# A change to a kernel

A Trainium2 kernel in raw Bass. Each change is traced through the code before it is run; then its result is given, and at the end why.

## The inputs

From the reference program:

~~~python
D_MODEL = 1024
BATCH = 1
SEQ = 512
DEPTH = 1
A_HEADS = 8
A_HEAD_DIM = 64
A_WIDTH = A_HEADS * A_HEAD_DIM
MOBA_BLOCK = 256
MOBA_TOPK = 3
MOBA_QCHUNK = 32
ROPE_THETA = 10000.0
B_HEADS = 4
B_HEAD_DIM = 128
B_WIDTH = B_HEADS * B_HEAD_DIM
MLSTM_CHUNK = 64
CONV_WIDTH = 4
D_FF = ((8 * D_MODEL + 3 * 256 - 1) // (3 * 256)) * 256
NORM_EPS = 1e-6
IN_SIZES = [A_WIDTH, A_WIDTH, A_WIDTH,
            2 * B_WIDTH,
            B_WIDTH, B_WIDTH,
            B_HEADS, B_HEADS,
            D_MODEL, D_MODEL]
IN_WIDTH = sum(IN_SIZES)
IN_SPLITS = [int(s) for s in np.cumsum(IN_SIZES)[:-1]]
CHUNK = 64
QBLK = 128
A_QBLK = CHUNK
HEAD_DIM = 64
A_DIM = A_HEADS * HEAD_DIM
IDX_HEADS = 8
IDX_DIM = 64
TOPK_MAX = 256
B_HEADS_2 = 8
B_DIM = B_HEADS_2 * HEAD_DIM
C_HEADS = 4
C_HEAD_DIM = 128
C_DIM = C_HEADS * C_HEAD_DIM
N_MEM = 256
N_BRANCH = 3
D_FF_2 = ((8 * D_MODEL // 3 + 255) // 256) * 256
REL_BUCKETS = 32
REL_MAX_DIST = 128
EPS = 1e-6
N_IN = sum(SPLIT_SIZES)
def setup_inputs(seed=0):
    out = dict(first_inputs(seed))
    for name, value in second_inputs(seed + 1).items():
        if name != "x":
            out[name + "_2"] = value
    return out
def setup_inputs(seed=0):
    import zlib
    import numpy as np
    out = dict(_drawn_inputs(seed))
    spreads = {}
    factors = {'b_igate': 64.0,
     'mlstm_norm_g': 3.429,
     'b_gate_2': 8.0,
     'g_mem_2': 8.0,
     'g_mix_post_2': 3.449,
     'g_ffn_pre_2': 3.342,
     'g_ffn_post_2': 16.196,
     'rel_bias_2': 4.226}
    for name, (base, spread) in spreads.items():
        noise = np.random.default_rng([zlib.crc32(name.encode()), seed]).standard_normal(out[name].shape)
        drawn = base * np.exp(spread * noise) if base else spread * noise
        out[name] = __import__('jax').numpy.asarray(drawn.astype(out[name].dtype))
    for name, factor in factors.items():
        out[name] = (out[name] * factor).astype(out[name].dtype)
    return out
~~~

## The kernel

This version passes the check below. Parts that the changes do not touch are left out, as marked.

~~~python
from contextlib import ExitStack, contextmanager
import numpy as np
import concourse.bass as bass
from concourse import mybir
from concourse.alu_op_type import AluOpType as ALU
F32 = mybir.dt.float32
F32R = mybir.dt.float32r
BF16 = mybir.dt.bfloat16
ACT = mybir.ActivationFunctionType
AX = mybir.AxisListType
P = 128
T = 512
QT = T // P
DM = 1024
KT = DM // P
MEM = 256
FF = 2816
FT = FF // P
NHA, DA = 8, 64
NHB, DB = 4, 128
# ... lines 21 to 25 left out
DENSE_SCALE = float(np.float32(DB ** -0.5))
IW_SCALE = float(np.float32(NHA ** -0.5))
R = 3
AHEAD = R - 1
# ... lines 30 to 36 stand in the diff
UNITS = 0
for _name, _n in STAGES:
    FIRST[_name] = UNITS
    UNITS += _n
VEC = {}
# ... lines 42 to 47 left out
TAB = {}
# ... lines 49 to 63 left out
    def step(self, ins):
        self.mark(ins)
        self.eng.wait_ge(self.sem, self.value())
# ... lines 67 to 78 left out
def build(nc, stream, xT, memT, vecs, tabs, relb, outT):
    with ExitStack() as ctx, ExitStack() as work:
# ... lines 81 to 92 left out
        w_hi = fixed("w_hi", [P, R, DM], F32R)
        w_lo = fixed("w_lo", [P, R, DM], F32R)
        u_hi = fixed("u_hi", [P, KT, T], F32R)
        o3 = at("o3", [P, KT, T], F32, place[0] - KT * T * 4)
        u_lo = fixed("u_lo", [P, KT, T], F32R)
        hT = fixed("hT", [P, KT, T], F32)
        mk = fixed("mk", [P, NHB, MEM], F32)
        mv = fixed("mv", [P, MEM // P, T], F32)
# ... lines 101 to 105 left out
        small = fixed("small", [P, 16], F32)
# ... lines 107 to 110 left out
        ones = kept[:, TAB["ones"]:TAB["ones"] + P]
        negtri = kept[:, TAB["negtri"]:TAB["negtri"] + P]
        negones = kept[:, TAB["negones"]:TAB["negones"] + P]
        before = kept[:, TAB["before"]:TAB["before"] + P]
        upto = kept[:, TAB["upto"]:TAB["upto"] + P]
        def ar(name, shape, dt, kib):
            return at(name, shape, dt, arena + int(kib * K))
        tmp = [ar(f"tmp{i}", [P, T], F32, 99 + 2 * i) for i in range(6)]
# ... lines 119 to 143 left out
        bq = ar("bq", [P, 4, T], F32, 0)
        bk = ar("bk", [P, 4, T], F32, 8)
        bv = ar("bv", [P, QT, T], F32, 16)
        y2b_hi = ar("y2b_hi", [P, 4, T], F32R, 0)
        y2b_lo = ar("y2b_lo", [P, 4, T], F32R, 8)
        aq = ar("aq", [P, 4, T], F32, 24)
        ak = ar("ak", [P, 4, T], F32, 32)
        av = ar("av", [P, QT, T], F32, 40)
        y2a_hi = ar("y2a_hi", [P, 4, T], F32R, 24)
        y2a_lo = ar("y2a_lo", [P, 4, T], F32R, 32)
        cq = ar("cq", [P, 4, T], F32, 48)
        y2c_hi = ar("y2c_hi", [P, 4, T], F32R, 48)
        y2c_lo = ar("y2c_lo", [P, 4, T], F32R, 56)
        iq = ar("iq", [P, 4, T], F32, 64)
# ... lines 158 to 165 left out
        bias = ar("bias", [P, NHA, T], F32, 83)
        st = [ar(f"st{i}", [P, T], F32, 64 + 2 * i) for i in range(4)]
        m2_hi = ar("m2_hi", [P, KT, T], F32R, 83)
# ... lines 169 to 174 stand in the diff
        buckets = ar("buckets", [32, 640], F32, 60)
        relb_in = ar("relb_in", [32, NHA], F32, 63)
        gvals = ar("gvals", [NHA, 640], F32, 64)
        ps = ctx.enter_context(nc.psum_tensor("ps", [P, 8, T], F32))
# ... lines 179 to 182 left out
        lo_ready = sem("lo_ready")
        w_used = sem("w_used")
        bank_free = [sem(f"bank_free{b}") for b in range(8)]
        loads = {n: sem(f"ld_{n}") for n in ("x", "mem", "vec", "kept", "masks", "rope", "bias_in", "g1", "g2", "bias", "ikdup")}
        dve_step = sem("dve_step")
        act_step = sem("act_step")
# ... lines 189 to 191 left out
        def named(n):
            if n not in nsem:
                nsem[n] = sem(n)
            return nsem[n]
# ... lines 196 to 199 left out
        def of_norm(name, kind, value):
            before_it = NORMS.index(name) * PER_NORM[kind] if kind in PER_NORM else SPLITS.index(name) * KT
            return named("norm_" + kind), before_it + value
        A_STEPS = [(h, t) for h in range(NHA) for t in range(QT)]
        C_STEPS = [(h, t) for h in range(NHB) for t in range(QT)]
# ... lines 205 to 239 left out
        def _(pool):
# ... lines 241 to 245 left out
            for t in range(UNITS // R * R, UNITS):
                pool.wait_ge(hi_ready, t + 1)
                pool.tensor_tensor(w_lo[:, t % R], w_raw[:, t % R], w_hi[:, t % R].bitcast(F32), ALU.subtract)\
                    .then_inc(lo_ready, 1)
        @block.tensor
        def _(pe):
            uses = [Tally(pe, bank_free[b]) for b in range(8)]
            mine = Tally(pe, pe_step)
            def acquire(b):
                v = uses[b].value()
                if not (isinstance(v, int) and v == 0):
                    pe.wait_ge(bank_free[b], v)
                uses[b].use()
            def split_mm(out, wh, wl, xh, xl, start, stop):
# ... lines 260 to 275 stand in the diff
                if q % 4 == 0:
                    pe.wait_ge(lo_ready, t + 1)
                    acquire(b)
                for k in range(2 * (q % 4), 2 * (q % 4) + 2):
                    c = slice(k * P, k * P + P)
                    m = split_mm(ps[:, b, :], w_hi[:, t % R, c], w_lo[:, t % R, c], u_hi[:, k], u_lo[:, k],
# ... lines 282 to 288 stand in the diff
                        if j == 0 and k2 == 0:
                            acquire(b)
                        k = 2 * j + k2
                        m = split_mm(ps[:, b, :], xh[:, k, i * P:i * P + P], xl[:, k, i * P:i * P + P],
                                     w_hi[:, t % R, k2 * T:k2 * T + T], w_lo[:, t % R, k2 * T:k2 * T + T],
                                     k == 0, k == KT - 1)
                m.then_inc(w_used, 1)
            def up_unit(t, slot, yh, yl, base=2):
                pe.wait_ge(lo_ready, t + 1)
                for n2 in range(2):
                    acquire(base + n2)
                    for k in range(4):
                        c = slice((4 * n2 + k) * P, (4 * n2 + k + 1) * P)
                        m = split_mm(ps[:, base + n2, :], w_hi[:, slot, c], w_lo[:, slot, c], yh[:, k], yl[:, k],
                                     k == 0, k == 3)
# ... lines 304 to 318 stand in the diff
                        for j in range(turn):
# ... lines 320 to 341 stand in the diff
                        def dyn(side, j=j):
# ... lines 343 to 348 stand in the diff
                pe.wait_ge(*of_norm(name, "acc", 1))
                pe.matmul(ps[:, 2, 0:n], ones, tmp_acc(name), start=True, stop=True).then_inc(named("norm_ms"), 1)
            def settle(banks):
# ... lines 352 to 358 stand in the diff
                settle([2, 3, 4, 5])
                for i in range(n + 4):
# ... lines 361 to 379 left out
                    if i < n:
# ... lines 381 to 383 left out
                        m = pe.matmul(ps[:, 2 + i % 2, 0:nk], head_q(h, t), head_k(h, nk), start=True, stop=not adds)
                        for j, (c0, c1, add) in enumerate(adds):
                            m = pe.matmul(ps[:, 2 + i % 2, c0:c1], identb[:, :], add, start=False,
# ... lines 387 to 393 stand in the diff
                return 6 + (h // 2) % 2, 64 * (h % 2), 64 * (h % 2) + 64
# ... lines 395 to 397 left out
                return lambda h, nk: x[64 * (h % 2):64 * (h % 2) + 64, h // 2, 0:nk]
# ... lines 399 to 404 stand in the diff
            acquire(5)
# ... lines 406 to 413 stand in the diff
            tokens("vb", [2, 3, 4, 5], u_hi, u_lo)
# ... lines 415 to 418 left out
            pe.wait_ge(loads["rope"], 64)
# ... lines 420 to 430 left out
            acquire(2)
            for t in range(QT):
# ... lines 433 to 438 stand in the diff
                  .then_inc(named("bc_negm"), 1)
                acquire(6)
# ... lines 441 to 443 left out
                for i in range(QT + 1):
# ... lines 445 to 452 left out
                    if i >= 1:
# ... lines 454 to 460 left out
                        pe.matmul(ps[:, 5, j * P:T], ones, x, start=j == 0, stop=j == QT - 1)\
# ... lines 462 to 472 stand in the diff
                [(consts, 3), (named("rope_done"), 8), (named("va_copied"), 4)], "gate1b")
# ... lines 474 to 478 left out
                up_unit(u + j, (u + j) % R, yh, yl, 2 * (j % 2))
# ... lines 480 to 487 stand in the diff
            tiles("iq", 4, u_hi, u_lo, ready=("n_mix2", "lo"))
            tiles("ikw", 1, u_hi, u_lo)
# ... lines 490 to 496 left out
            pe.wait_ge(loads["ikdup"], 16)
            for s, (t, h) in enumerate(I_STEPS):
                b = 2 + s % 4
                acquire(b)
# ... lines 501 to 524 stand in the diff
                    acquire(b)
                    r = slice(64 * (h % 2), 64 * (h % 2) + 64)
# ... lines 527 to 548 stand in the diff
                        acquire(bo)
# ... lines 550 to 568 left out
            with repeat(pe, 4, [(uses[b], 2) for b in range(4)]) as i:
                for j, kind in enumerate("ggbggc"):
                    t, slot = i * 6 + (u + j), (u + j) % R
                    if kind == "g":
                        tile_unit(t, slot, j % 3, u_hi, u_lo)
                    else:
                        up_unit(t, slot, *((y2b_hi, y2b_lo) if kind == "b" else (y2c_hi, y2c_lo)))
            tiles_loop("out2", 8, m2_hi, m2_lo, ready=named("m2_lo_done"))
# ... lines 577 to 584 stand in the diff
        def _(act):
            own = Tally(act, act_step)
# ... lines 587 to 590 left out
            def feed(t, slot, turn):
                act.wait_ge(landed[slot], 16 * turn + 16)
                if not (isinstance(t, int) and t < R):
                    act.wait_ge(w_used, t - (R - 1))
                act.activation(w_hi[:, slot], w_raw[:, slot], ACT.Copy).then_inc(hi_ready, 1)
            def feed_after(t):
                if t + AHEAD < UNITS:
                    feed(t + AHEAD, (t + AHEAD) % R, (t + AHEAD) // R)
# ... lines 599 to 601 left out
            def norm_act(name, src, n):
                for k in range(KT):
                    square(name, src, n, k)
                root(name, n)
            def square(name, src, n, k):
                if k == 0:
                    own.step(act.activation(tmp[2][:, 0:n], src(k), ACT.Square))
                    act.sem_inc(named("norm_sq"), 1)
                else:
                    if k >= 3:
                        act.wait_ge(*of_norm(name, "add", k - 2))
                    act.activation(tmp[k % 2][:, 0:n], src(k), ACT.Square).then_inc(named("norm_sq"), 1)
            def root(name, n):
                act.wait_ge(*of_norm(name, "ms", 1))
                own.step(act.activation(tmp[3][:, 0:n], ps[:, 2, 0:n], ACT.Ln, scale=1.0 / DM, bias=small[:, 8:9]))
                act.sem_inc(bank_free[2], 1)
# ... lines 618 to 625 stand in the diff
                    feed_after(t)
                    act.wait_ge(w_used, t + 1)
                    b = (j + off) % 2
                    own.step(act.activation(dst(j), ps[:, b, 0:cols], func, scale=scale))
                    act.sem_inc(bank_free[b], 1)
                    act.sem_inc(named(name + "_copied"), 1)
            def token_copies(name, banks, dst):
                for j in range(4):
                    feed_after(FIRST[name] + j)
                act.wait_ge(w_used, FIRST[name] + 4)
                for i, b in enumerate(banks):
                    own.step(act.activation(dst[:, i], ps[:, b, :], ACT.Copy))
                    act.sem_inc(bank_free[b], 1)
                    act.sem_inc(named(name + "_copied"), 1)
# ... lines 640 to 655 left out
            def softmax_act(name, steps, keys, biased, opens_after, yhi, between=None):
                n = len(steps)
                for i in range(n + 5):
                    if between and i % 4 == 0 and i < n:
                        feed_after(FIRST[between] + i // 4)
                    s = i - 2
                    if 0 <= s < n:
                        nk = keys[steps[s][1]]
                        act.wait_ge(named(name + "_t"), s + 1)
                        if s >= 2:
                            act.wait_ge(named(name + "_av"), s - 1)
                        act.activation(probsT[s % 2][:, 0:nk], ps[:, 4 + s % 2, 0:nk], ACT.Copy)\
                           .then_inc(named(name + "_pt"), 1)
                    if i < n:
                        nk = keys[steps[i][1]]
                        c = i % 4
                        act.wait_ge(named(name + "_nb"), i + 1)
                        act.activation(probs[c][:, 0:nk], probs[c][:, 0:nk] if biased else ps[:, 2 + i % 2, 0:nk],
                                       ACT.Exp, bias=small[:, c:c + 1], scale=-1.0 if biased else 1.0,
                                       accum_out=small[:, 4 + c:5 + c]).then_inc(named(name + "_p"), 1)
                    s = i - 5
                    if s >= 0 and opens_after(*steps[s]) is not None:
                        y, b = opens_after(*steps[s])
                        act.wait_ge(named(name + "_av"), s + 1)
                        act.activation(yhi[:, y], ps[:, b, :], ACT.Copy).then_inc(named(name + "_yhi"), 1)
            def pair_end(h, t):
                return (h // 2, 6 + (h // 2) % 2) if h % 2 == 1 and t == QT - 1 else None
            def head_end(h, t):
# ... lines 684 to 688 left out
            act.wait_ge(loads["mem"], 16)
            norm_act("n_mem", lambda k: mem_in[:, k], MEM)
            norm_hi("n_mem", um_hi, MEM)
            act.wait_ge(loads["kept"], 16)
            act.wait_ge(loads["masks"], 16)
# ... lines 694 to 711 stand in the diff
            t = FIRST["gif"]
            feed_after(t)
            act.wait_ge(w_used, t + 1)
            own.step(act.activation(rows[:, 0, :], ps[0:4, 0, :], ACT.Copy))
            own.step(act.activation(rows[:, 1, :], ps[32:36, 0, :], ACT.Copy))
            act.sem_inc(bank_free[0], 1)
            act.sem_inc(named("rows_in"), 1)
            for j in range(8):
                t = FIRST["qkb"] + j
                feed_after(t)
                if j == 0:
                    act.wait_ge(named("rows_abs"), 1)
                    own.step(act.activation(rows[:, 2, :], rows[:, 2, :], ACT.Exp))
                    act.activation(rows[:, 2, :], rows[:, 2, :], ACT.Ln, bias=1.0).then_inc(named("rows_ln"), 1)
# ... lines 726 to 739 left out
            for j in range(8):
# ... lines 741 to 747 left out
                own.step(act.activation(tmp[j % 2][:, :], ps[:, j % 2, :], ACT.Copy,
                                        scale=DA ** -0.5 if j < 4 else 1.0))
# ... lines 750 to 756 left out
            for h in range(NHB):
# ... lines 758 to 761 left out
                act.sem_inc(bank_free[6], 1)
                for i in range(QT):
# ... lines 764 to 766 left out
                    if i % 3 == 0:
                        feed_after(FIRST["gate1a"] + 2 * h + i // 3)
# ... lines 769 to 776 stand in the diff
            act.wait_ge(named("yb_done"), 4)
            softmax_act("moba", A_STEPS, KEYS, False, pair_end, ya_hi, "gate1b")
# ... lines 779 to 788 left out
            def merge_act():
                u = FIRST["up2a"]
                sigmoids()
                for j in range(4):
                    feed_after(u + j)
                    for k in (2 * j, 2 * j + 1):
                        act.wait_ge(named("gate2a_copied"), k + 1)
                        act.activation(g2a[:, k], g2a[:, k], ACT.Sigmoid,
                                       bias=vec[:, VEC["bg"] + k:VEC["bg"] + k + 1]).then_inc(named("gate2a"), 1)
# ... lines 798 to 860 left out
            act.dma_start(bias[:, :, :], bass.AP(g_rep.tensor, 127, [[NHA * 640 - 1, P], [640, NHA], [1, T]]))\
               .then_inc(loads["bias"], 16)
# ... lines 863 to 865 left out
            act.wait_ge(w_used, t + 1)
            own.step(act.activation(ik[0:64, :], ps[0:64, 0, :], ACT.Copy))
            act.dma_start(ik[64:128, :], ik[0:64, :]).then_inc(loads["ikdup"], 16)
            own.step(act.activation(iwt[:, :], ps[64:64 + NHA, 0, :], ACT.Copy))
            act.sem_inc(bank_free[0], 1)
            act.sem_inc(named("iwt_done"), 1)
            act.sem_inc(named("iq_copied"), 1)
            act.wait_ge(named("iw_ps"), 1)
# ... lines 874 to 880 stand in the diff
                own.step(act.activation(tmp[2 + s % 2][:, 0:KEYS[t]], ps[:, 2 + s % 4, 0:KEYS[t]], ACT.Relu,
# ... lines 882 to 898 stand in the diff
                                            scale=DA ** -0.5 if q < 4 else 1.0))
                    act.sem_inc(bank_free[b], 1)
# ... lines 901 to 903 left out
                if s < n:
# ... lines 905 to 907 left out
                    own.step(act.activation(st[0][:, 0:w], st[0][:, 0:w], ACT.Exp))
# ... lines 909 to 916 stand in the diff
                    if j >= 2:
                        act.wait_ge(named("sb_av"), j - 1)
# ... lines 919 to 926 stand in the diff
                        act.activation(y2b_hi[:, h // 2], ps[:, pair_bank(h), :], ACT.Copy).then_inc(named("sb_yhi"), 1)
# ... lines 928 to 942 left out
        def _(dve):
            own = Tally(dve, dve_step)
# ... lines 945 to 955 left out
            def norm_split(name, gain, src, n, hi, lo):
                dve.wait_ge(*of_norm(name, "rs", 1))
                def low(k):
                    dve.wait_ge(*of_norm(name, "hi", k + 1))
                    step(dve.tensor_tensor(lo[:, k], tmp[4 + k % 2][:, 0:n], hi[:, k].bitcast(F32), ALU.subtract))
                    dve.sem_inc(named("norm_lo"), 1)
                for k in range(KT):
                    step(dve.scalar_tensor_tensor(out=tmp[4 + k % 2][:, 0:n], in0=src(k), scalar=v(gain, k),
                                                  in1=tmp[3][:, 0:n], op0=ALU.mult, op1=ALU.mult))
                    dve.sem_inc(named("norm_u"), 1)
# ... lines 966 to 981 stand in the diff
                        c = i % 4
                        src = ps[:, 2 + i % 2, 0:nk]
                        nb = small[:, c:c + 1]
                        dve.wait_ge(named(name + "_s"), i + 1)
                        if i >= 4:
                            dve.wait_ge(named(name + "_t"), i - 3)
                        if biased:
                            m = dve.tensor_tensor_reduce(probs[c][:, 0:nk], src, bias[:, h, T - nk:T], -1.0, 3.0e38,
                                                         ALU.add, ALU.min, nb)
                        else:
                            m = dve.tensor_reduce(nb, src, AX.X, ALU.max, negate=True)
                        m.then_inc(named(name + "_nb"), 1)
                    s = i - 1
                    if 0 <= s < n:
                        c, nk = s % 4, keys[steps[s][1]]
                        dve.wait_ge(named(name + "_p"), s + 1)
                        step(dve.reciprocal(small[:, 9 + c:10 + c], small[:, 4 + c:5 + c]))
                        dve.tensor_scalar(probs[c][:, 0:nk], probs[c][:, 0:nk], small[:, 9 + c:10 + c], None,
                                          ALU.mult).then_inc(named(name + "_pn"), 1)
                    s = i - 6
                    if s >= 0 and opens_after(*steps[s]) is not None:
                        y, b = opens_after(*steps[s])
                        dve.wait_ge(named(name + "_yhi"), y + 1)
                        step(dve.tensor_tensor(ylo[:, y], ps[:, b, :], yhi[:, y].bitcast(F32), ALU.subtract))
                        dve.sem_inc(bank_free[b], 1)
                        dve.sem_inc(named(name + "_y"), 1)
            def pair_end(h, t):
                return (h // 2, pair_bank(h)) if h % 2 == 1 and t == QT - 1 else None
            def head_end(h, t):
# ... lines 1011 to 1017 left out
            dve.sem_inc(named("n_mem_done"), 1)
# ... lines 1019 to 1135 left out
            def merge_dve():
# ... lines 1137 to 1144 left out
                made = Tally(dve, named("merge2_ge"))
                dve.sem_inc(named("merge2_gused"), 2)
                with repeat(dve, 4, [(own, 12), (made, 4)]) as i:
                    for br in range(2):
                        made.use()
                        made.use()
                        dve.wait_ge(named("merge2_ge"), made.value())
                        dve.wait_ge(w_used, i * 6 + (u + 3 * br + 3))
                        for g in range(2):
                            acc = tmp[2 + g][:, :].unsqueeze(1)
                            step(dve.tensor_tensor(tmp[4][:, :], ps[:, 2 + g, :], tmp[g][:, :], ALU.mult))
                            dve.sem_inc(bank_free[2 + g], 1)
                            before_it = g2a[:, bass.ds(i * 2 + g, 1)] if br == 0 else acc
                            step(dve.tensor_tensor(acc, before_it, tmp[4][:, :].unsqueeze(1), ALU.add))
                            dve.sem_inc(named("merge2_gused"), 1)
# ... lines 1160 to 1166 stand in the diff
                dve.sem_inc(bank_free[j % 2], 1)
# ... lines 1168 to 1172 left out
            def ffn_dve(name):
                u, per = FIRST[name], 2 * R
                made = Tally(dve, named(name + "_e"))
                dve.sem_inc(named(name + "_eused"), 1)
                def pair(t, k):
                    made.use()
                    dve.wait_ge(named(name + "_e"), made.value())
# ... lines 1180 to 1234 left out
            for t in range(1, QT):
# ... lines 1236 to 1239 left out
                    step(dve.match_replace(w, top8[:, :], w, TAKEN))
# ... lines 1241 to 1253 stand in the diff
                    z = ps[:, 2 + s % 4, 0:w]
# ... lines 1255 to 1263 stand in the diff
                    dve.sem_inc(named("sb_abs"), 1)
                    dve.wait_ge(named("sb_ln"), s + 1)
                    step(dve.tensor_tensor(sp[:, 0:w], sp[:, 0:w], st[1][:, 0:w], ALU.add))
# ... lines 1267 to 1281 stand in the diff
                        dve.wait_ge(named("sb_yhi"), y + 1)
                        step(dve.tensor_tensor(y2b_lo[:, y], ps[:, pair_bank(h), :], y2b_hi[:, y].bitcast(F32),
                                               ALU.subtract))
                        dve.sem_inc(bank_free[pair_bank(h)], 1)
                        dve.sem_inc(named("sb_y"), 1)
            dve.wait_ge(loads["bias"], 16)
            softmax_dve("dsa", A_STEPS, KEYS, True, pair_end, y2a_hi, y2a_lo, "gate2a", lambda k: g2a[:, k])
            merge_dve()
            for j in range(KT):
                dve.wait_ge(w_used, FIRST["out2"] + j + 1)
                step(dve.tensor_copy(o2[:, j], ps[:, j % 2, :]))
                dve.sem_inc(bank_free[j % 2], 1)
# ... lines 1294 to 1348 left out
        both = np.stack([k_tiles(w[:, :FF]), k_tiles(w[:, FF:])], 1)
        return both.reshape(2 * FT, P, DM)
    s = {
        "mk": [k_tiles(cols(kv, 0, 512))], "mv": [k_pairs(cols(kv, 512, 512))],
        "gif": [k_tiles(padded((0, cols(w1, 3584, 4)), (32, cols(w1, 3588, 4))))],
# ... lines 1354 to 1360 left out
        "iq": [k_tiles(cols(w2, 1536, 512))], "ikw": [k_tiles(padded((0, cols(w2, 2048, 72))))],
        "cq": [k_tiles(cols(w2, 3656, 512))], "bv": [k_pairs(cols(w2, 3144, 512))],
        "bq": [k_tiles(cols(w2, 2120, 512))], "bk": [k_tiles(cols(w2, 2632, 512))],
        "av": [k_pairs(cols(w2, 1024, 512))], "aq": [k_tiles(cols(w2, 0, 512))],
        "ak": [k_tiles(cols(w2, 512, 512))],
# ... lines 1366 to 1443 left out
~~~

## The check

Each version is built for the chip and then run in the instruction-level simulator with its race detector on. The run must end, and the outputs must be finite and agree with the reference within bounds. A version can fail by a data race, a semaphore race, a deadlock, NaN or inf, wrong values, a read of memory that it has not written, or a refusal by the build. The simulator fills memory that was never written with NaN and refuses most reads of bytes that still belong to an earlier tile.

## Change 1, to the kernel above

~~~diff
--- before.py
+++ after.py
@@ -30,7 +30,7 @@
 STAGES = [
     ("mk", 4), ("mv", 4), ("gif", 1), ("qkb", 8), ("vb", 4), ("ob", 4), ("va", 4), ("qa", 4), ("ka", 4),
     ("gate1a", 8), ("gate1b", 8), ("up1", 8), ("out1", 8), ("ffn1", 44), ("down1a", 11), ("down1b", 11),
-    ("iq", 4), ("ikw", 1), ("cq", 4), ("bv", 4), ("bq", 4), ("bk", 4), ("av", 4), ("aq", 4), ("ak", 4),
+    ("iq", 4), ("ikw", 1), ("cq", 4), ("bv", 4), ("av", 4), ("bq", 4), ("bk", 4), ("aq", 4), ("ak", 4),
     ("gate2a", 8), ("up2a", 4), ("merge2", 24), ("out2", 8), ("ffn2", 44), ("down2a", 11), ("down2b", 11),
 ]
 FIRST = {}
@@ -169,6 +169,8 @@
         m2_lo = ar("m2_lo", [P, KT, T], F32R, 64)
         g2a = ar("g2a", [P, KT, T], F32, 64)
         o2 = ar("o2", [P, KT, T], F32, 0)
+        soft = [st[2], st[3], tmp[4], tmp[5]]
+        sums = [tmp[2], tmp[3], ar("sum2", [P, T], F32, 74), ar("sum3", [P, T], F32, 76)]
         zero_l = ar("zero_l", [P, P], BF16, 72)
         zero_r = ar("zero_r", [P, T], BF16, 73)
         tab_in = ar("tab_in", [P, 2 * P], F32, 96)
@@ -260,16 +262,27 @@
                 pe.matmul(out, wh, xh, start=start, stop=False)
                 pe.matmul(out, wh, xl, start=False, stop=False)
                 return pe.matmul(out, wl, xh, start=False, stop=stop)
-            def tile_unit(t, slot, b, xh, xl, n=T, ready=None):
+            def tile_unit(t, slot, b, xh, xl, n=T):
                 pe.wait_ge(lo_ready, t + 1)
                 acquire(b)
                 for k in range(KT):
-                    if ready is not None:
-                        pe.wait_ge(*(of_norm(*ready, k + 1) if isinstance(ready, tuple) else (ready, k + 1)))
                     c = slice(k * P, k * P + P)
                     m = split_mm(ps[:, b, 0:n], w_hi[:, slot, c], w_lo[:, slot, c], xh[:, k], xl[:, k],
                                  k == 0, k == KT - 1)
                 m.then_inc(w_used, 1)
+            def two_units(t, xh, xl, n, ready):
+                pe.wait_ge(lo_ready, t + 2)
+                acquire(0)
+                acquire(1)
+                for k in range(KT):
+                    pe.wait_ge(*(of_norm(*ready, k + 1) if isinstance(ready, tuple) else (ready, k + 1)))
+                    c = slice(k * P, k * P + P)
+                    for j in range(2):
+                        slot = (t + j) % R
+                        m = split_mm(ps[:, j, 0:n], w_hi[:, slot, c], w_lo[:, slot, c], xh[:, k], xl[:, k],
+                                     k == 0, k == KT - 1)
+                        if k == KT - 1:
+                            m.then_inc(w_used, 1)
             def quarter(name, q, off=0):
                 t = FIRST[name] + q // 4
                 b = (q // 4 + off) % 2
@@ -282,7 +295,7 @@
                                  k == 0, k == KT - 1)
                 if q % 4 == 3:
                     m.then_inc(w_used, 1)
-            def token_unit(t, j, banks, xh, xl, ready=None):
+            def token_unit(t, j, banks, xh, xl):
                 pe.wait_ge(lo_ready, t + 1)
                 for k2 in range(2):
                     for i, b in enumerate(banks):
@@ -304,15 +317,18 @@
                 m.then_inc(w_used, 1)
             def tiles(name, n, xh, xl, cols=T, ready=None):
                 u = FIRST[name]
-                for j in range(n):
-                    tile_unit(u + j, (u + j) % R, j % 2, xh, xl, cols, ready if j == 0 else None)
+                if ready:
+                    two_units(u, xh, xl, cols, ready)
+                for j in range(2 if ready else 0, n):
+                    tile_unit(u + j, (u + j) % R, j % 2, xh, xl, cols)
             def tokens(name, banks, xh, xl):
                 for j in range(4):
                     token_unit(FIRST[name] + j, j, banks, xh, xl)
-            def tiles_loop(name, n, xh, xl, ready=None):
+            def tiles_loop(name, n, xh, xl, ready):
                 u, turn = FIRST[name], 2 * R
-                for j in range(turn):
-                    tile_unit(u + j, (u + j) % R, j % 2, xh, xl, T, ready if j == 0 else None)
+                two_units(u, xh, xl, T, ready)
+                for j in range(2, turn):
+                    tile_unit(u + j, (u + j) % R, j % 2, xh, xl)
                 turns = n // turn
                 if turns > 1:
                     with repeat(pe, turns - 1, [(uses[0], turn // 2), (uses[1], turn // 2)]) as i:
@@ -320,22 +336,26 @@
                             tile_unit(i * turn + (u + turn + j), (u + j) % R, j % 2, xh, xl)
                 for j in range(turns * turn, n):
                     tile_unit(u + j, (u + j) % R, j % 2, xh, xl)
-            def down(name, banks):
+            def down(name, banks, made=None):
                 u = FIRST[name]
                 def unit(t, slot, xh, xl, first=False, last=False):
                     pe.wait_ge(lo_ready, t + 1)
-                    for k2 in range(2):
-                        for n, b in enumerate(banks):
-                            if first and k2 == 0:
-                                acquire(b)
-                            c = slice(k2 * T + n * P, k2 * T + n * P + P)
-                            m = split_mm(ps[:, b, :], w_hi[:, slot, c], w_lo[:, slot, c], xh(k2), xl(k2),
-                                         first and k2 == 0, last and k2 == 1)
-                            if last and k2 == 1 and n < 3:
-                                m.then_inc(named(name), 1)
+                    order = [(n, k2) for n in range(4) for k2 in range(2)] if last else \
+                        [(n, k2) for k2 in range(2) for n in range(4)]
+                    for n, k2 in order:
+                        b = banks[n]
+                        if first and k2 == 0:
+                            acquire(b)
+                        c = slice(k2 * T + n * P, k2 * T + n * P + P)
+                        m = split_mm(ps[:, b, :], w_hi[:, slot, c], w_lo[:, slot, c], xh(k2), xl(k2),
+                                     first and k2 == 0, last and k2 == 1)
+                        if last and k2 == 1 and n < 3:
+                            m.then_inc(named(name), 1)
                     m.then_inc(w_used, 1)
                 def sides(k):
                     return (lambda k2: a_hi[:, k + k2]), (lambda k2: a_lo[:, k + k2])
+                if made:
+                    pe.wait_ge(made, FT - 2)
                 unit(u, u % R, *sides(0), first=True)
                 with pe.Fori(0, 3) as i:
                     for j in range(R):
@@ -343,6 +363,8 @@
                             return lambda k2: side[:, bass.ds(i * (2 * R) + (2 * (1 + j) + k2), 1)]\
                                 .rearrange("p a n -> p (a n)")
                         unit(i * R + (u + 1 + j), (u + 1 + j) % R, dyn(a_hi), dyn(a_lo))
+                if made:
+                    pe.wait_ge(made, FT)
                 unit(u + 10, (u + 10) % R, *sides(20), last=True)
             def norm(name, n):
                 acquire(2)
@@ -352,7 +374,7 @@
                 for b in banks:
                     if uses[b].value():
                         pe.wait_ge(bank_free[b], uses[b].value())
-            def softmax_attention(name, steps, head_q, head_k, keys, values, extra, out_of, opens, ready, between=None):
+            def softmax_attention(name, steps, head_q, head_k, keys, values, extra, out_of, opens, ready, between=None, off=0):
                 n = len(steps)
                 for s, v in ready:
                     pe.wait_ge(s, v)
@@ -387,7 +409,7 @@
                                           stop=j == len(adds) - 1)
                         m.then_inc(named(name + "_s"), 1)
                         if between:
-                            quarter(between, i)
+                            quarter(between, i, off)
             def tmp_acc(name):
                 return tmp[2][:, 0:MEM] if name == "n_mem" else tmp[2][:, :]
             def pair_rows(h):
@@ -399,6 +421,7 @@
             pe.wait_ge(loads["kept"], 16)
             norm("n_mem", MEM)
             tiles("mk", 4, um_hi, um_lo, MEM, ready=("n_mem", "lo"))
+            norm("n_mix", T)
             tokens("mv", [2, 3], um_hi, um_lo)
             pe.wait_ge(loads["bias_in"], 32)
             acquire(4)
@@ -406,8 +429,8 @@
             pe.matmul(ps[0:NHA, 4, 0:320], relb_in[:, :], buckets[:, 0:320], start=True, stop=True)
             pe.matmul(ps[0:NHA, 5, 0:320], relb_in[:, :], buckets[:, 320:640], start=True, stop=True)\
               .then_inc(named("g_ps"), 1)
-            norm("n_mix", T)
-            tiles("gif", 1, u_hi, u_lo, ready=("n_mix", "lo"))
+            pe.wait_ge(*of_norm("n_mix", "lo", KT))
+            tiles("gif", 1, u_hi, u_lo)
             u = FIRST["qkb"]
             for j in range(8):
                 tile_unit(u + j, (u + j) % R, (j + 1) % 2, u_hi, u_lo)
@@ -433,6 +456,10 @@
                 m = pe.matmul(ps[:, 2, NHB * t:NHB * t + NHB], rows[:, 3, t * P:t * P + P], ident[0:4, 0:4],
                               start=True, stop=True)
             m.then_inc(named("acol_ps"), 1)
+            def mean_square(h):
+                pe.wait_ge(named("ml_sq"), h + 1)
+                acquire(5)
+                pe.matmul(ps[:, 5, :], ones, tmp[1][:, :], start=True, stop=True).then_inc(named("ml_ms"), 1)
             for h in range(NHB):
                 acquire(7)
                 pe.matmul(ps[:, 7, :], sel[:, h * P:h * P + P], rows[:, 5, :], start=True, stop=True)\
@@ -462,11 +489,11 @@
                           .then_inc(named("ml_nd"), 1)
                     if i < QT:
                         quarter("gate1a", 8 * h + 1 + i)
+                    if i == 0 and h >= 1:
+                        mean_square(h - 1)
                 for q in range(QT + 1, 8):
                     quarter("gate1a", 8 * h + q)
-                pe.wait_ge(named("ml_sq"), h + 1)
-                acquire(6)
-                pe.matmul(ps[:, 6, :], ones, tmp[1][:, :], start=True, stop=True).then_inc(named("ml_ms"), 1)
+            mean_square(NHB - 1)
             softmax_attention(
                 "moba", A_STEPS, hq(qa), hk(ka), KEYS, lambda h, kb: va[:, kb, h * DA:h * DA + DA],
                 lambda t: [(t * P, t * P + P, maska[:, :])], pair_rows, lambda h, t: h % 2 == 0 and t == 0,
@@ -480,8 +507,7 @@
             tiles_loop("out1", 8, m1_hi, m1_lo, ready=named("m1_lo_done"))
             norm("n_ffn", T)
             tiles_loop("ffn1", 44, u_hi, u_lo, ready=("n_ffn", "lo"))
-            pe.wait_ge(named("ffn1_a"), FT)
-            down("down1a", [2, 3, 4, 5])
+            down("down1a", [2, 3, 4, 5], named("ffn1_a"))
             down("down1b", [6, 7, 0, 1])
             norm("n_fin", T)
             norm("n_mix2", T)
@@ -501,24 +527,24 @@
                 r = slice(64 * (h % 2), 64 * (h % 2) + 64)
                 pe.matmul(ps[:, b, 0:KEYS[t]], iq[r, h // 2, t * P:t * P + P], ik[r, 0:KEYS[t]],
                           start=True, stop=True).then_inc(named("ix_s"), 1)
-            for name, off in (("cq", 1), ("bv", None), ("bq", 1), ("bk", 1), ("av", None)):
-                if off is None:
-                    tokens(name, [2, 3, 4, 5], u_hi, u_lo)
-                else:
-                    for j in range(4):
-                        t = FIRST[name] + j
-                        tile_unit(t, t % R, (j + off) % 2, u_hi, u_lo)
+                if s < 16:
+                    quarter("cq", s, 1)
+            tokens("bv", [2, 3, 4, 5], u_hi, u_lo)
+            tokens("av", [2, 3, 4, 5], u_hi, u_lo)
+            for j in range(4):
+                t = FIRST["bq"] + j
+                tile_unit(t, t % R, (j + 1) % 2, u_hi, u_lo)
             softmax_attention(
                 "mem", C_STEPS, lambda h, t: cq[:, h, t * P:t * P + P], lambda h, nk: mk[:, h, 0:nk],
                 [MEM] * QT, lambda h, kb: mv[:, kb, h * DB:h * DB + DB], lambda t: [],
                 lambda h: (6 + h % 2, 0, P), lambda h, t: t == 0,
-                [(named("cq_copied"), 4), (named("mk_copied"), 4), (named("mv_copied"), 2)])
+                [(named("cq_copied"), 4), (named("mk_copied"), 4), (named("mv_copied"), 2)], "bk", 1)
             pe.wait_ge(named("bq_copied"), 4)
             pe.wait_ge(named("bk_copied"), 4)
             pe.wait_ge(named("bv_copied"), 4)
             pe.wait_ge(named("zeros"), 2)
             n = len(B_STEPS)
-            for s in range(n + 2):
+            for s in range(n + 3):
                 if s < n:
                     h, i = B_STEPS[s]
                     b = 2 + s % 4
@@ -527,22 +553,22 @@
                     pe.matmul(ps[:, b, 0:T - i * P], bk[r, h // 2, i * P:i * P + P], bq[r, h // 2, i * P:T],
                               start=True, stop=True).then_inc(named("sb_z"), 1)
                     quarter("aq" if s < 16 else "ak", s % 16, 1)
-                if 1 <= s <= n:
-                    j = s - 1
+                if 2 <= s < n + 2:
+                    j = s - 2
                     h, i = B_STEPS[j]
                     b = 2 + j % 4
                     w = T - i * P
                     pe.wait_ge(named("sb_sp"), j + 1)
-                    pe.matmul(ps[:, b, 0:w], negtri, st[2 + j % 2][:, 0:w], start=False, stop=False,
+                    pe.matmul(ps[:, b, 0:w], negtri, soft[j % 4][:, 0:w], start=False, stop=False,
                               skip_group_check=True)
                     if i < QT - 1:
                         pe.wait_ge(named("sb_acc"), 3 * h + (QT - 1 - i))
-                        pe.matmul(ps[:, b, P:w], negones, tmp[2 + i % 2][:, (i + 1) * P:T], start=False, stop=False,
+                        pe.matmul(ps[:, b, P:w], negones, sums[(3 * h + QT - 2 - i) % 4][:, (i + 1) * P:T], start=False, stop=False,
                                   skip_group_check=True)
                     pe.matmul(ps[:, b, 0:P], identb[:, :], maskb[:, :], start=False, stop=True,
                               skip_group_check=True).then_inc(named("sb_e"), 1)
-                if s >= 2:
-                    j = s - 2
+                if s >= 3:
+                    j = s - 3
                     h, i = B_STEPS[j]
                     bo, p0, p1 = pair_rows(h)
                     if h % 2 == 0 and i == QT - 1:
@@ -577,8 +603,7 @@
             norm("n_post2", T)
             norm("n_ffn2", T)
             tiles_loop("ffn2", 44, u_hi, u_lo, ready=("n_ffn2", "lo"))
-            pe.wait_ge(named("ffn2_a"), FT)
-            down("down2a", [2, 3, 4, 5])
+            down("down2a", [2, 3, 4, 5], named("ffn2_a"))
             down("down2b", [6, 7, 0, 1])
             norm("n_fpost2", T)
         @block.scalar
@@ -618,8 +643,10 @@
                 act.activation(tmp[3][:, 0:n], tmp[3][:, 0:n], ACT.Exp, scale=-0.5).then_inc(named("norm_rs"), 1)
             def norm_hi(name, dst, n):
                 for k in range(KT):
-                    act.wait_ge(*of_norm(name, "u", k + 1))
-                    act.activation(dst[:, k], tmp[4 + k % 2][:, 0:n], ACT.Copy).then_inc(named("norm_hi"), 1)
+                    norm_hi_tile(name, dst, n, k)
+            def norm_hi_tile(name, dst, n, k):
+                act.wait_ge(*of_norm(name, "u", k + 1))
+                act.activation(dst[:, k], tmp[4 + k % 2][:, 0:n], ACT.Copy).then_inc(named("norm_hi"), 1)
             def copies(name, n, dst, off=0, scale=1.0, cols=T, func=ACT.Copy):
                 for j in range(n):
                     t = FIRST[name] + j
@@ -694,18 +721,36 @@
             act.activation(identb[:, :], ident, ACT.Copy).then_inc(consts, 1)
             act.activation(maska[:, :], tab_in[:, 0:P], ACT.Copy).then_inc(consts, 1)
             act.activation(maskb[:, :], tab_in[:, P:2 * P], ACT.Copy).then_inc(consts, 1)
-            copies("mk", 4, lambda j: mk[:, j, :], cols=MEM)
-            token_copies("mv", [2, 3], mv)
+            next_square = 0
+            for j in range(4):
+                t = FIRST["mk"] + j
+                feed_after(t)
+                act.wait_ge(w_used, t + 1)
+                own.step(act.activation(mk[:, j, :], ps[:, j % 2, 0:MEM], ACT.Copy))
+                act.sem_inc(bank_free[j % 2], 1)
+                act.sem_inc(named("mk_copied"), 1)
+                if j == 0:
+                    act.wait_ge(loads["x"], 16)
+                    act.wait_ge(named("n_mem_done"), 1)
+                while next_square < min(KT, 3 * j + 2):
+                    square("n_mix", lambda k: hT[:, k], T, next_square)
+                    next_square += 1
+            root("n_mix", T)
+            for j in range(4):
+                feed_after(FIRST["mv"] + j)
+                for k in (2 * j, 2 * j + 1):
+                    norm_hi_tile("n_mix", u_hi, T, k)
+            act.wait_ge(w_used, FIRST["mv"] + 4)
+            for i, b in enumerate((2, 3)):
+                own.step(act.activation(mv[:, i], ps[:, b, :], ACT.Copy))
+                act.sem_inc(bank_free[b], 1)
+                act.sem_inc(named("mv_copied"), 1)
             act.wait_ge(named("g_ps"), 1)
             own.step(act.activation(gvals[:, 0:320], ps[0:NHA, 4, 0:320], ACT.Copy))
             act.sem_inc(bank_free[4], 1)
             own.step(act.activation(gvals[:, 320:640], ps[0:NHA, 5, 0:320], ACT.Copy))
             act.sem_inc(bank_free[5], 1)
             act.dma_start(g_one.rearrange("(h m) -> h m", h=NHA), gvals[:, :]).then_inc(loads["g1"], 16)
-            act.wait_ge(loads["x"], 16)
-            act.wait_ge(named("n_mem_done"), 1)
-            norm_act("n_mix", lambda k: hT[:, k], T)
-            norm_hi("n_mix", u_hi, T)
             act.wait_ge(loads["g1"], 16)
             act.dma_start(g_rep.rearrange("(p m) -> p m", p=P),
                           g_one.rearrange("(a m) -> a m", a=1).broadcast_to([P, NHA * 640])).then_inc(loads["g2"], 16)
@@ -769,8 +814,8 @@
                 act.wait_ge(named("ml_h"), h + 1)
                 act.activation(tmp[1][:, :], tmp[2][:, :], ACT.Square).then_inc(named("ml_sq"), 1)
                 act.wait_ge(named("ml_ms"), h + 1)
-                own.step(act.activation(tmp[3][:, :], ps[:, 6, :], ACT.Ln, scale=1.0 / DB, bias=small[:, 8:9]))
-                act.sem_inc(bank_free[6], 1)
+                own.step(act.activation(tmp[3][:, :], ps[:, 5, :], ACT.Ln, scale=1.0 / DB, bias=small[:, 8:9]))
+                act.sem_inc(bank_free[5], 1)
                 act.activation(tmp[3][:, :], tmp[3][:, :], ACT.Exp, scale=-0.5).then_inc(named("ml_rs"), 1)
                 act.wait_ge(named("ml_y"), h + 1)
                 act.activation(yb_hi[:, h], tmp[2][:, :], ACT.Copy).then_inc(named("yb_hi"), 1)
@@ -874,7 +919,17 @@
             own.step(act.activation(iws[:, :], ps[:, 6, 0:QT * NHA], ACT.Copy, scale=IW_SCALE))
             act.sem_inc(bank_free[6], 1)
             act.sem_inc(named("iws_done"), 1)
+            def cq_copy(j):
+                act.wait_ge(w_used, FIRST["cq"] + j + 1)
+                b = (j + 1) % 2
+                own.step(act.activation(cq[:, j, :], ps[:, b, :], ACT.Copy, scale=DENSE_SCALE))
+                act.sem_inc(bank_free[b], 1)
+                act.sem_inc(named("cq_copied"), 1)
             for s, (t, h) in enumerate(I_STEPS):
+                if s % 4 == 0 and s < 16:
+                    feed_after(FIRST["cq"] + s // 4)
+                if s % 4 == 2 and 4 < s < 20:
+                    cq_copy(s // 4 - 1)
                 act.wait_ge(named("ix_s"), s + 1)
                 if s >= 2:
                     act.wait_ge(named("ix_w"), s - 1)
@@ -882,17 +937,16 @@
                                         scale=DA ** -0.5))
                 act.sem_inc(bank_free[2 + s % 4], 1)
                 act.sem_inc(named("ix_r"), 1)
-            copies("cq", 4, lambda j: cq[:, j, :], 1, scale=DENSE_SCALE)
+            cq_copy(3)
             token_copies("bv", [2, 3, 4, 5], bv)
+            token_copies("av", [2, 3, 4, 5], av)
             copies("bq", 4, lambda j: bq[:, j, :], 1, scale=DA ** -0.5)
-            copies("bk", 4, lambda j: bk[:, j, :], 1)
-            token_copies("av", [2, 3, 4, 5], av)
-            softmax_act("mem", C_STEPS, [MEM] * QT, False, head_end, y2c_hi)
+            softmax_act("mem", C_STEPS, [MEM] * QT, False, head_end, y2c_hi, "bk")
             act.wait_ge(named("mem_y"), 4)
             n = len(B_STEPS)
-            for s in range(n + 2):
+            for s in range(n + 3):
                 q = s // 4 - 1
-                if s % 4 == 1 and q >= 0:
+                if s % 4 == 1 and 0 <= q < 8:
                     act.wait_ge(w_used, FIRST["aq"] + q + 1)
                     b = (q + 1) % 2
                     own.step(act.activation((aq if q < 4 else ak)[:, q % 4, :], ps[:, b, :], ACT.Copy,
@@ -909,8 +963,8 @@
                     if s >= 1:
                         act.wait_ge(named("sb_sp"), s)
                     act.activation(st[1][:, 0:w], st[0][:, 0:w], ACT.Ln, bias=1.0).then_inc(named("sb_ln"), 1)
-                if 1 <= s <= n:
-                    j = s - 1
+                if 2 <= s < n + 2:
+                    j = s - 2
                     h, i = B_STEPS[j]
                     w = T - i * P
                     act.wait_ge(named("sb_e"), j + 1)
@@ -919,8 +973,8 @@
                     own.step(act.activation(tmp[j % 2][:, 0:w], ps[:, 2 + j % 4, 0:w], ACT.Exp))
                     act.sem_inc(bank_free[2 + j % 4], 1)
                     act.sem_inc(named("sb_a"), 1)
-                if s >= 2:
-                    j = s - 2
+                if s >= 3:
+                    j = s - 3
                     h, i = B_STEPS[j]
                     if h % 2 == 1 and i == 0:
                         act.wait_ge(named("sb_av"), j + 1)
@@ -966,16 +1020,16 @@
                     if k >= 1:
                         low(k - 1)
                 low(KT - 1)
-            def filled(name, k, kept_at):
+            def filled(name, k, kept_at, off=0):
                 dve.wait_ge(w_used, FIRST[name] + k + 1)
-                step(dve.tensor_copy(kept_at(k), ps[:, k % 2, :]))
-                dve.sem_inc(bank_free[k % 2], 1)
+                step(dve.tensor_copy(kept_at(k), ps[:, (k + off) % 2, :]))
+                dve.sem_inc(bank_free[(k + off) % 2], 1)
                 dve.sem_inc(named(name + "_copied"), 1)
-            def softmax_dve(name, steps, keys, biased, opens_after, yhi, ylo, between=None, kept_at=None):
+            def softmax_dve(name, steps, keys, biased, opens_after, yhi, ylo, between=None, kept_at=None, off=0):
                 n = len(steps)
                 for i in range(n + 6):
                     if between and i % 4 == 1 and 1 < i < n + 4:
-                        filled(between, i // 4 - 1, kept_at)
+                        filled(between, i // 4 - 1, kept_at, off)
                     if i < n:
                         h, t = steps[i]
                         nk = keys[t]
@@ -1160,7 +1214,7 @@
                     for g in range(2):
                         split_up(tmp[2 + g][:, :].unsqueeze(1), m2_hi[:, bass.ds(i * 2 + g, 1)],
                                  m2_lo[:, bass.ds(i * 2 + g, 1)])
-                dve.sem_inc(named("m2_lo_done"), KT)
+                        dve.sem_inc(named("m2_lo_done"), 1)
             for j in range(KT):
                 dve.wait_ge(w_used, FIRST["out1"] + j + 1)
                 step(dve.tensor_tensor(hT[:, j], ps[:, j % 2, :], hT[:, j], ALU.add))
@@ -1241,13 +1295,13 @@
                 step(dve.tensor_scalar(pick[:, MOFF[t]:MOFF[t] + KEYS[t]], w, TAKEN, MASKED,
                                        ALU.not_equal, ALU.mult))
                 dve.sem_inc(named("picked"), 1)
-            softmax_dve("mem", C_STEPS, [MEM] * QT, False, head_end, y2c_hi, y2c_lo)
+            softmax_dve("mem", C_STEPS, [MEM] * QT, False, head_end, y2c_hi, y2c_lo, "bk", lambda k: bk[:, k], 1)
             step(dve.memset(zero_l[:, :], 0.0))
             dve.sem_inc(named("zeros"), 1)
             step(dve.memset(zero_r[:, :], 0.0))
             dve.sem_inc(named("zeros"), 1)
             n = len(B_STEPS)
-            for s in range(n + 2):
+            for s in range(n + 3):
                 if s < n:
                     h, i = B_STEPS[s]
                     w = T - i * P
@@ -1255,9 +1309,9 @@
                     dve.wait_ge(named("sb_z"), s + 1)
                     if s >= 1:
                         dve.wait_ge(named("sb_ln"), s)
-                    sp = st[2 + s % 2]
-                    if s >= 2:
-                        dve.wait_ge(named("sb_e"), s - 1)
+                    sp = soft[s % 4]
+                    if s >= 4:
+                        dve.wait_ge(named("sb_e"), s - 3)
                     step(dve.tensor_scalar(sp[:, 0:w], z, 0.0, None, ALU.max))
                     step(dve.scalar_tensor_tensor(out=st[0][:, 0:w], in0=sp[:, 0:w], scalar=-2.0, in1=z,
                                                   op0=ALU.mult, op1=ALU.add))
@@ -1267,15 +1321,14 @@
                     step(dve.tensor_tensor(sp[:, 0:P], sp[:, 0:P], before, ALU.mult))
                     dve.sem_inc(named("sb_sp"), 1)
                     if i > 0:
-                        new, old = tmp[2 + (i - 1) % 2], tmp[2 + i % 2]
-                        if s >= 1:
-                            dve.wait_ge(named("sb_e"), s)
+                        c = 3 * h + QT - 1 - i
+                        new, old = sums[c % 4], sums[(c - 1) % 4]
                         if i < QT - 1:
                             step(dve.tensor_tensor(new[:, (i + 1) * P:T], old[:, (i + 1) * P:T], sp[:, P:w], ALU.add))
                         step(dve.tensor_copy(new[:, i * P:(i + 1) * P], sp[:, 0:P]))
                         dve.sem_inc(named("sb_acc"), 1)
-                if s >= 2:
-                    j = s - 2
+                if s >= 3:
+                    j = s - 3
                     h, i = B_STEPS[j]
                     if h % 2 == 1 and i == 0:
                         y = h // 2
~~~

### Trace

1. The diff in order:
   - STAGES: `av` moves before `bq`.
   - New rings `soft` (st[2], st[3], tmp[4], tmp[5]) and `sums` (tmp[2], tmp[3], arena 74 and 76 KiB).
   - PE: `two_units` on banks 0/1; `down` reordered with a `made` wait; `off` for quarters; n_mix norm before `mv`; mLSTM mean square moved from bank 6 to 5 and delayed.
   - PE: `cq` quarters go inside the index loop, `av` after `bv`, `bk` inside the memory softmax, and the sb loop is one step deeper.
   - ACT: matching moves, with `cq_copy` inside the index loop.
   - DVE: `filled` with `off`, `m2_lo_done` by one, new sb waits.

2. `two_units(t=u)`: `lo_ready` u+2 needs unit u+1 fed. `feed_after(u-1)` feeds u+1 and waits, besides `landed`, only for `w_used` u-1, which is not a unit of this stage. At k=7 the increments of `w_used` come j=0, then j=1, in unit order. The two banks are separate, so the start flags do not meet. No cycle appears.

3. `down`: the first unit reads a[0..1] and the nine loop units read a[2..19], against a wait of FT-2 = 20. The last unit reads 20 and 21 after FT = 22. In the last unit, order (n,k2) ends with n=3, k2=1, which carries `w_used`; n=0..2 each increment the name once. The accumulation order per bank is unchanged. Sound, if `ffn1_a` counts tiles in order; its increments are left out.

4. n_mix early. Could bank 2 lock? PE's `norm` acquires bank 2 after `mk`, then `mv` acquires it again and needs `root("n_mix")`. ACT runs squares 0-1 (j=0), 2-4 (j=1), 5-7 (j=2), then `root`, before any feed for mv+0. Units 4 and 5 were fed by mk j=2 and 3. feed(6) waits `w_used` 4 and feed(7) waits 5, both reached. The tmp reuse is guarded by `n_mem_done`. The DVE lines are left out; no printed line blocks this.

5. mLSTM `mean_square(h-1)` at i=0 of head h takes bank 5. Would the den accumulation in bank 5 already be open? That matmul stands under `if i >= 1`, so its first write comes later. Its acquire is left out, as is the release of the gate banks. PE's quarter 8h now precedes the mean square of head h-1, and whether DVE frees that bank before `ml_rs` cannot be seen. An open point, not a finding.

6. sb rings. At s DVE waits `sb_e` s-3, so step s-4 is complete, the last reader of `soft[s%4]`. For sums, c = 3h+m at s = 4h+m. Its slot held c-4, read by step s-4 (m≥1) or s-5 (m=0), both complete. PE's index 3h+QT-2-i is the previous c, with `sb_acc` 3h+QT-1-i. zero_l and zero_r end at 74 KiB, and sum2/sum3 cover 74-78. g2a covers 64-80 and is filled during dsa, so a tile living into dsa cannot lie there. PE acquires bank 2+s%4 for step s after ACT's exp of s-4 at ACT iteration s-2. It closes. The copies for aq/ak run q=0..7 at s=5..33, each once.

7. `m2_lo_done`: 4 trips × 2 = 8 = KT. The own count of 12 per trip is 8 for products and sums plus 2 per `split_up`, so each increment follows completed steps.

8. Memory softmax with `bk`: 16 C_STEPS give 16 quarters, 4 units, on banks 1,0,1,0. `filled` with off=1 reads (k+1)%2, at i=5,9,13,17. Matches.

9. Index loop, ACT: `if s % 4 == 2 and 4 < s < 20: cq_copy(s // 4 - 1)`. By hand: s=6 → 0, s=10 → 1, s=14 → 2, s=18 → 3. After the loop stands `cq_copy(3)`. Is s=18 reached? I_STEPS is left out. The DVE selection runs `for t in range(1, QT)` and writes `pick` for t=1,2,3, each needing scores of NHA=8 heads. That gives at least 24 steps. The guards `if s < 16` on PE and `s < 16` on ACT would also be idle with 16 steps. So unit 3 is copied twice.

10. What does the second copy do? It reads bank (3+1)%2 = 0 again. PE's next write there is bq+1, whose weights ACT feeds later in its own order, so this read is ordered and cq receives the same values. `cq_copied` becomes 5, harmless for the wait of 4. But `act.sem_inc(bank_free[b], 1)` leaves `bank_free[0]` one above the number of uses released.

11. Follow bank 0. Let N be the uses through cq+3; `bank_free[0]` is N+1 after the second copy. PE's bq+1 (j=1, bank 0) waits N: passes properly. PE's bq+3 (j=3, bank 0) waits N+1, already met, though ACT's copy of bq+1 should supply it. Does another wait order them? `lo_ready` for bq+3 follows `feed_after(bq+1)`, issued in `copies` before `act.wait_ge(w_used, t + 1)` and before the activation reading bank 0. PE's bq+2 uses bank 1, freed by the copy of bq+0. Nothing makes PE wait for the copy of bq+1. In typical timing that copy ends while bq+2 streams, so values may survive, but no edge orders the ACT read with the TensorE write. The Trainium skill's PSUM page says two engines on one bank and quadrant need a semaphore between them.

12. The surplus persists: bk+1 on bank 0 would pass on the release of bq+1 while bq+3 may still be read by ACT, and later users inherit it. No wait can starve, since the count is too high, so this is no deadlock.

13. Ranking: the double `cq_copy(3)` follows from printed arithmetic plus the three-tile selection loop, and breaks bank 0's guard first at bq+3. A semaphore finding is less likely, as ACT alone increments up to there. The mLSTM order remains an unseen risk. The forecast is a data race on PSUM bank 0.

Verdict before the run: it fails with a data race (chance of passing: 12 in 100).

### Result

The version failed with a data race.

~~~text
PsumBankConflict: PSUM bank conflict (core 0): PE WRITE(ps) and the earlier Activation READ(ps) both use PSUM bank 0, partitions 0-31, and nothing orders them: the earlier instruction is Activation instruction #474 and engine PE is only synchronized with Activation instructions through #473.
Prior Instruction I-7854 : ACT Activation wait:S[w_used]>=154 out=[dt.float32@bq_114_set+512:[[2048, 128], [1, 512]]] in=[dt.float32@ps_set:[[4096, 128], [1, 512]], 0, 0.125, 0] func=ActivationFunctionType.Copy  update:S[act_step]++1
Current Instruction I-3883 :  PE Matmult wait:S[bank_free0]>=58 out=[dt.float32@ps_set:[[4096, 128], [1, 512]]] in=[dt.float32r@u_hi_52_set:[[4096, 128], [1, 512]], dt.float32r@w_hi_50_set+2048:[[3072, 128], [1, 128]]] start_tensor_calc=True stop_tensor_calc=False tile_size=(128, 128) tile_position=(0, 0) 
~~~

## Trying a fix

Steps 9 to 11 found this: ACT #474, waiting `w_used` 154, is the copy of bq+1 (unit 153); PE's write from slot 2 is bq+3 (unit 155), passed by `bank_free0` 58 one release early. The repair must leave one `cq_copy(3)`; stopping the loop at s=14 does.

~~~diff
--- before.py
+++ after.py
@@ -929,5 +929,5 @@
                 if s % 4 == 0 and s < 16:
                     feed_after(FIRST["cq"] + s // 4)
-                if s % 4 == 2 and 4 < s < 20:
+                if s % 4 == 2 and 4 < s < 18:
                     cq_copy(s // 4 - 1)
                 act.wait_ge(named("ix_s"), s + 1)
~~~

The loop now copies cq units 0, 1 and 2, and the call after it copies unit 3, so four uses get four releases and bq+3 waits for the copy of bq+1. The later copy starves nobody: bank 0 is next needed by bq+1, after it in ACT's order. The remaining risk lies in code the run had not reached, chiefly the moved `av` tile and the arena slots of `sums`, whose neighbours are left out. Chance of passing: 80 in 100.

The patched version passed the check.

The run confirms that one release per use orders bq+3 behind the copy of bq+1; the patched version was not run on a chip. The patch cures the fault and gives up only the copy of tile 3 inside the index loop. The forecast counts the moved `av` tile as "code the run had not reached", but `token_copies("av", [2, 3, 4, 5], av)` precedes the bq copies in ACT's order; the readers of `av` come later.

## Why change 1 failed

The deciding rule is the one step 11 takes from the Trainium skill's PSUM page: the hardware does not arbitrate between two engines on one bank and quadrant, and a collision raises an error. The missing edge is therefore real on a chip: PE works through bq+2 between the two accesses, but that does not order them. Before the change, `copies("cq", ...)` released each unit's bank exactly once.

The trace in hindsight. The forecast was right, and steps 9 to 11 decided it. One remark in step 13 is false: ACT is not alone in incrementing `bank_free[0]` up to there, since DVE also releases bank 0, for instance with `dve.sem_inc(bank_free[j % 2], 1)` in the `out1` loop. The forecast does not rest on that remark. A clause in step 4 is false too: unit 4 is mv+0, and `feed_after` at mk j=2 feeds it before `root`, as that step's next sentence implies; only the feeds issued by `feed_after(FIRST["mv"] + j)` follow `root`. Its conclusion on bank 2 does not depend on that clause.

Step 9 inferred at least 24 index steps because `I_STEPS` is left out. The failure supports that the list reaches s = 18, where the loop's own call of `cq_copy(3)` lies; it does not fix the exact length. Step 12's hazard at bk+1 rests on left-out waits. By then PE may already depend on ACT exponentials issued after the bq+3 copy, so it stays unproven.

Step 5's doubt about the mLSTM order, and step 4's about DVE, are settled in the simulator by the patched version, which keeps those lines. Steps 3 and 7 also leaned on left-out increments and `split_up`.

To carry over. When copies that release a PSUM bank are moved into another loop, list every call by index, including the one left after the loop. A repeated release may leave the data right, yet it satisfies a later acquire one use too early.
